# A change to a kernel

A Trainium2 kernel in raw Bass. Each change is traced through the code before it is run; then its result is given, and at the end why.

## The inputs

From the reference program:

~~~python
D_MODEL = 1024
BATCH = 1
SEQ = 256
DEPTH = 1
HEAD_DIM = 64
BRANCH_WIDTH = D_MODEL // 2
N_BRANCHES = 4
N_HEADS = BRANCH_WIDTH // HEAD_DIM
SSM_HEADS = N_HEADS
SSM_GROUPS = 2
SSM_STATE = 128
SSM_CONV = 4
SSM_CHUNK = 256
SSM_BC = SSM_GROUPS * SSM_STATE
SSM_CONV_DIM = BRANCH_WIDTH + 2 * SSM_BC
MOBA_BLOCK = 256
MOBA_TOPK = 3
MOBA_Q_CHUNK = 64
FOX_Q_BLOCK = 128
SWA_WINDOW = 128
SWA_KV_HEADS = 2
REL_BUCKETS = 32
REL_MAX_EXACT = REL_BUCKETS // 2
REL_MAX_DISTANCE = 1024
N_BIAS_HEADS = 2 * N_HEADS
D_FF = 256 * math.ceil(8 * D_MODEL / 3 / 256)
NORM_EPS = 1e-6
SPLIT_SIZES = (
    BRANCH_WIDTH,
    SSM_CONV_DIM,
    SSM_HEADS,
    3 * BRANCH_WIDTH,
    3 * BRANCH_WIDTH,
    N_HEADS,
    BRANCH_WIDTH,
    2 * SWA_KV_HEADS * HEAD_DIM,
    N_BRANCHES * D_MODEL,
)
D_IN_PROJ = sum(SPLIT_SIZES)
SPLIT_POINTS = [int(v) for v in np.cumsum(SPLIT_SIZES)[:-1]]
CHUNK = 64
Q_BLOCK = 128
N_MIX_HEADS = D_MODEL // HEAD_DIM
RWKV_DECAY_LORA = 64
def setup_inputs(seed=0):
    out = dict(first_inputs(seed))
    for name, value in second_inputs(seed + 1).items():
        if name != "x":
            out[name + "_2"] = value
    return out
def setup_inputs(seed=0):
    import zlib
    import numpy as np
    out = dict(_drawn_inputs(seed))
    spreads = {}
    factors = {'conv_b': 3.3,
     'sinks': 2.795,
     'rwkv_w2_2': 6.622,
     'rwkv_a0_2': 4.159,
     'rwkv_k_k_2': 118.866,
     'rwkv_k_a_2': 3.15,
     'rwkv_gn_g_2': 15.496,
     'rwkv_gn_b_2': 39.949,
     'mla_q_norm_g_2': 8.0,
     'mla_kv_norm_g_2': 8.0,
     'mla_q_qk_g_2': 8.0,
     'mla_k_qk_g_2': 8.0,
     'gdn_o_norm_g_2': 13.124,
     'ln_ffn_g_2': 3.564,
     'rwkv_r_k_2': 4.069}
    for name, (base, spread) in spreads.items():
        noise = np.random.default_rng([zlib.crc32(name.encode()), seed]).standard_normal(out[name].shape)
        drawn = base * np.exp(spread * noise) if base else spread * noise
        out[name] = jnp.asarray(drawn.astype(out[name].dtype))
    for name, factor in factors.items():
        out[name] = (out[name] * factor).astype(out[name].dtype)
    return out
~~~

## The kernel

This version passes the check below. Parts that the changes do not touch are left out, as marked.

~~~python
from contextlib import ExitStack
import concourse.bass as bass
from concourse import mybir
F32 = mybir.dt.float32
F32R = mybir.dt.float32r
I32 = mybir.dt.int32
ALU = mybir.AluOpType
ACT = mybir.ActivationFunctionType
AX_X = mybir.AxisListType.X
P = 128
S = 256
TT = S // P
D = 1024
KD = D // P
# ... lines 15 to 61 left out
PARAMS = [("norm_mix", 8), ("norm_ffn", 8), ("ln_mix", 8), ("ln_ffn", 8), ("conv_w", 32), ("conv_b", 8),
# ... lines 63 to 91 left out
def norm_fills(n):
    return [(("norm", n, b), 4 + b) for b in range(4)]
# ... lines 94 to 139 left out
def build(nc, x, weights, params, params2, consts, tables, rel_bias, norm_final, positions, table_dram, out):
    with ExitStack() as ctx:
# ... lines 142 to 144 left out
        def sem(name):
            if name not in sems:
                sems[name] = ctx.enter_context(nc.semaphore(name))
            return sems[name]
# ... lines 149 to 156 left out
        X = sb("X", [P, TT, D])
        HN = placed("HN", [P, TT, D])
        HT = placed("HT", [P, KD, S])
        PRM = sb("PRM", [P, NP1])
        CST = sb("CST", [P, NC])
        NF = sb("NF", [P, D])
# ... lines 163 to 172 left out
        ARENA = placed("ARENA", [P, 26112])
        OVER_HT, OVER_HN = over("OVER_HT", "HT", 0, [KD, S]), over("OVER_HN", "HN", 0, [KD, S])
        MIX_LOW = over("MIX_LOW", "ARENA", 17408, [KD, S])
        FIRST_HIGH, FIRST_LOW = over("FIRST_HIGH", "BIAS", 0, [KD, S]), over("FIRST_LOW", "BIAS", KD * S, [KD, S])
        IN2_HIGH, IN2_LOW = over("IN2_HIGH", "ARENA", 11008, [KD, S]), over("IN2_LOW", "ARENA", 13056, [KD, S])
# ... lines 178 to 185 left out
        OWN_PARTS = {("down1", 5, 0): (over("DOWN1_HIGH", "HT", 0, [PIECE]), over("DOWN1_LOW", "ARENA", 22016, [PIECE])),
                     ("down2", 7, 1): (over("DOWN2_HIGH", "HT", 0, [PIECE]), over("DOWN2_LOW", "HN", 0, [PIECE])),
                     ("branch", 0, 1): (over("BRANCH_HIGH", "ARENA", 14336, [PIECE]), over("BRANCH_LOW", "HT", 0, [PIECE])),
# ... lines 189 to 198 left out
        def prm(name, j=0, n=1):
            a = PCOL[name][0] + j
            return PRM[:, a:a + n]
# ... lines 202 to 227 left out
        HEAD_BIAS = HT
# ... lines 229 to 263 left out
        LATE_ROWS, HEADS = NF[:, 512:896], NF[:, 896:992]
# ... lines 265 to 274 left out
        YM = NF[:, 0:512].rearrange("p (t w) -> p t w", t=TT)
        YT2 = HT
        HF2 = area(24576, 2, 512)
        BK = [ctx.enter_context(nc.psum_tensor(f"bank{i}", [P, 512], F32)) for i in range(8)]
        def bank_of(name):
            return BK[FILLS[FILL_AT[name]][1]]
        def job_bank(job):
            return BK[JOB_AT[job] % 4]
        def fill_arrived(eng, name):
            eng.wait_ge(sem("fills_written"), FILL_AT[name] + 1)
            return bank_of(name)
        def fill_out(ins, name):
            ins.then_inc(sem(f"fill_out{FILLS[FILL_AT[name]][1]}"), 1)
        def wait_fill_out(eng, name):
            f = FILL_AT[name]
            eng.wait_ge(sem(f"fill_out{FILLS[f][1]}"), FILL_USES[f] + 1)
# ... lines 291 to 337 left out
                eng.wait_ge(sem("fills_written"), FILL_AT[kind, 3] + 1)
# ... lines 339 to 362 left out
        def _(sp):
            for k, (kind, i, width) in enumerate(CHUNKS):
# ... lines 365 to 380 left out
                if k == 2:
                    sp.dma_start(NF[:, :], norm_final).then_inc(sem("late_in"), 16)
                    sp.dma_start(POS[:, :], positions).then_inc(sem("late_in"), 16)
                sp.dma_start(rings[k % NRING][:, 0:width], src).then_inc(sem(f"weights_in{k % NRING}"), 16)
            for b in range(4):
                wait_fill_out(sp, ("down2", b))
                tt, dc = divmod(b, 2)
                sp.dma_start(out[0, tt * P:(tt + 1) * P, dc * 512:(dc + 1) * 512],
                             X[:, tt, dc * 512:(dc + 1) * 512]).then_inc(sem("out_stored"), 16)
# ... lines 390 to 410 left out
        def _(pe):
# ... lines 412 to 433 left out
                ins.then_inc(sem("fills_written"), 1)
# ... lines 435 to 447 left out
            def product_f(o, w, a, n=P):
                for k in range(KD):
                    wait_operand(k)
                    ins = pe.matmul(o, w[:, k, a:a + n], HT[:, k, :], start=(k == 0), stop=(k == KD - 1))
                return ins
            def norm_transposes(n):
                banks = []
                for b in range(4):
                    banks.append(open_fill(("norm", n, b)))
# ... lines 457 to 467 left out
                            ins.then_inc(sem("fills_written"), 1)
                state["operand"] = ("norm", n)
# ... lines 470 to 733 left out
            def down(kind, high, low, nk, ready, fills):
                o = [bank_of((fills, b)) for b in range(4)]
# ... lines 736 to 744 left out
                for c in range(nk // 2 - 2):
                    for k in range(2):
                        ready(2 * c + k)
                        for b in range(4):
                            ins = part(c, k, b)
                    ins.then_inc(sem(kind + "_pieces_read"), 1)
                ready(nk - 1)
                for b in range(4):
                    for c in (nk // 2 - 2, nk // 2 - 1):
                        for k in range(2):
                            ins = part(c, k, b)
                    close_fill(ins)
            def last_mix_transposes():
                pe.wait_ge(sem("mixed_by_dve"), 3)
                mix_transposes((2, 3))
            state["operand"] = ("mix_T",)
            t_half("out1", 0, 0, OVER_HT, MIX_LOW, between=last_mix_transposes)
            t_half("out1", 0, 1, OVER_HT, MIX_LOW)
            t_jobs_split("out1", 1, OVER_HT, MIX_LOW)
            norm_transposes(1)
            for i in range(FF1_CHUNKS):
                f_jobs_split("ffn1", i)
            down("down1", HID1_HIGH, HID1_LOW, FF1_KT, lambda t: pe.wait_ge(sem("hidden_split"), t // 2 + 1), "down1")
            norm_transposes(2)
            stream2 = (IN2_HIGH, IN2_LOW)
            w = split_piece("in2", 0, 0)
            o = open_job(("in2", 0, 0))
            for t in range(2):
                ins = product3(o[:, t * S:(t + 1) * S], [[part[:, k, t * P:(t + 1) * P] for k in range(KD)] for part in w],
                               [[part[:, k, :] for k in range(KD)] for part in stream2])
            close_job(ins)
            w = split_piece("in2", 0, 1)
            o = open_job(("in2", 0, 1))
            product3(o[:, 0:S], [[part[:, k, 0:P] for k in range(KD)] for part in w],
                     [[part[:, k, :] for k in range(KD)] for part in stream2])
            for tt in range(TT):
                ins = product3(o[:, S + tt * ROPE:S + (tt + 1) * ROPE],
                               [[part[:, k, tt * P:(tt + 1) * P] for k in range(KD)] for part in stream2],
                               [[part[:, k, P:P + ROPE] for k in range(KD)] for part in w])
            close_job(ins)
# ... lines 785 to 790 stand in the diff
                    for t in tiles:
                        ins = pe.matmul(o[:, 2 * n + tt:2 * n + tt + 1], SQM[:, t, tt * P:(tt + 1) * P], ones[:, 0:1],
                                        start=(t == tiles[0]), stop=(t == tiles[-1]))
            close_fill(ins)
            for tt in range(TT):
                o = open_fill(("mla_q", tt))
                for t in range(2):
                    ins = pe.matmul(o[:, 0:MH * QK], CQF[:, t, tt * P:(tt + 1) * P],
                                    prm2("uq", t * 384, 384), start=(t == 0), stop=(t == 1))
                close_fill(ins)
            for tt in range(TT):
                o = open_fill(("mla_kv", tt))
                close_fill(pe.matmul(o[:, :], CQF[:, 2, tt * P:(tt + 1) * P], prm2("ukv", 0, 512),
                                     start=True, stop=True))
            f_job_split("in2", 1, 1, *stream2)
            def tile_slots(names):
                for name, tiles in zip(names, ((0, 1), (2,))):
                    o = open_fill(name)
                    for n, t in enumerate(tiles):
                        yield o[:, n * S:(n + 1) * S], t, t == tiles[-1]
            def head_sums(names, src, ready, count):
                pe.wait_ge(sem(ready), count)
                for o, t, last in tile_slots(names):
                    ins = pe.matmul(o, prm2("blockones", 0, P), src[:, t, :], start=True, stop=True)
# ... lines 815 to 821 stand in the diff
                for j, t in enumerate(tiles):
                    for pb, o in zip((0, HD), banks):
                        ins = pe.matmul(o[:, j * S:(j + 1) * S], prm2("w2a2", t * P, P)[pb:pb + HD, :],
                                        LO[pb:pb + HD, 0, :], start=True, stop=True)
                        if t == tiles[-1]:
                            close_fill(ins)
            w = chunk("in2", 3, KD, 396)
            o = open_job(("in2", 3, 0))
            for t in range(2):
                ins = product_f(o[:, t * S:(t + 1) * S], w, t * P)
            close_job(ins)
            pe.wait_ge(sem("lora_by_dve"), 1)
            for o, t, last in tile_slots([("rw_g", 0), ("rw_g", 1)]):
                ins = pe.matmul(o, prm2("g2", t * P, P), LO[:, 1, :], start=True, stop=True)
                if last:
                    close_fill(ins)
            def row_sums(o, src):
                for c in range(2):
                    for t in range(3):
                        ins = pe.matmul(o[32 * c:32 * c + 32, :], HEADS[:, 32 * t:32 * t + 32], src[:, t, c * P:(c + 1) * P],
                                        start=(t == 0), stop=(t == 2))
                return ins
            pe.wait_ge(sem("rw_squares"), 1)
            pe.wait_ge(sem("heads_by_pool"), 1)
            pe.wait_ge(sem("selectors_by_act"), 1)
            close_fill(row_sums(open_fill(("kk_ss",))[:, 0:P], T3))
            close_job(product_f(open_job(("in2", 3, 1))[:, 0:S], w, 2 * P))
            o = open_job(("in2", 3, 2))
            for k in range(KD):
                for t, pb in enumerate((0, 32)):
                    ins = pe.matmul(o[pb:pb + RH, 0:S], w[:, k, 384 + RH * t:384 + RH * (t + 1)], HT[:, k, :],
                                    start=(k == 0), stop=(k == KD - 1))
            close_job(ins)
            pe.wait_ge(sem("mla_qk_ready"), 1)
            for n, src in enumerate((QM, KM)):
                for b in range(2):
                    o = open_fill(("mla_T", 2 * n + b))
                    for j in range(2):
                        for tt in range(TT):
                            ins = pe.transpose(o[0:QK, j * S + tt * P:j * S + (tt + 1) * P],
# ... lines 862 to 1195 left out
            def x_transposes(dc):
                for tt in range(TT):
                    wait_job_out(pe, ("out2", dc, tt))
                for b in (2 * dc, 2 * dc + 1):
                    o = open_fill(("norm", 3, b))
                    for j in range(2):
                        for tt in range(TT):
                            k = 2 * b + j
                            ins = pe.transpose(o[:, j * S + tt * P:j * S + (tt + 1) * P],
                                               X[:, tt, k * P:(k + 1) * P], ident)
# ... lines 1206 to 1213 left out
            state["operand"] = ("norm", 3)
# ... lines 1215 to 1232 left out
        def conv_weights(n):
            if n < 8:
                return [prm("conv_w", 8 * tap + n) for tap in range(4)], prm("conv_b", n)
# ... lines 1236 to 1250 left out
        def _(act):
            for tt in range(TT):
                act.dma_start(X[:, tt, :], x[0, tt * P:(tt + 1) * P, :]).then_inc(sem(f"x{tt}_in"), 16)
# ... lines 1254 to 1263 left out
            def half_squares(m, tt, dc):
# ... lines 1265 to 1274 left out
                act.activation(junk, X[:, tt, cols], ACT.Square, accum_out=HALF_SUMS[:, 0, tt, dc:dc + 1])\
# ... lines 1276 to 1291 left out
            def scale_second(m):
                act.wait_ge(sem("token_scales"), 2 * TOKEN_NORMS[m] + 2)
                src, scale = (HN, TWO_SCALES[:, 1, 1:2]) if m == 2 else (X, RSTD[:, 1:2])
                act.activation(HN[:, 1, 512:D], src[:, 1, 512:D], ACT.Copy, scale=scale).then_inc(sem("hn1_second"), 1)
            def split_high(k):
# ... lines 1297 to 1313 left out
                act.activation(like_source(piece_parts(k)[0], k), piece_source(k), ACT.Copy).then_inc(sem("pieces_high"), 1)
            def norm_gains(n, banks=range(4)):
                gain = [prm("norm_mix", 0, 8), prm("norm_ffn", 0, 8), prm("ln_mix", 0, 8), prm("ln_ffn", 0, 8)][n]
                high = (FIRST_HIGH, OVER_HT, IN2_HIGH, OVER_HT)[n]
                for b in banks:
                    o = fill_arrived(act, ("norm", n, b))
                    for j in range(2):
                        k = 2 * b + j
                        ins = act.activation(high[:, k, :], o[:, j * S:(j + 1) * S], ACT.Copy, scale=gain[:, k:k + 1])
                    ins.then_inc(sem("operand_high"), 1)
            def stage(job, reader):
# ... lines 1325 to 1329 left out
                act.activation(staged(job), o[:, :], ACT.Copy)
                return o
            stage_readers = []
            def gate_high(p):
# ... lines 1334 to 1340 left out
                act.activation(high, src, ACT.Copy).then_inc(sem("gate_high"), 1)
            def conv_tap(n, release=True):
# ... lines 1343 to 1352 left out
                else:
                    ins = act.activation(ACC[:, n % 2, :], src, ACT.Copy, scale=w[3])
# ... lines 1355 to 1367 left out
            def take(job, dst, scale=1.0):
                o = job_arrived(act, job)
                job_out(act.activation(dst, o[:, :], ACT.Copy, scale=scale), job)
            def take_fill(name, dst, n, scale=1.0, rows=P):
                o = fill_arrived(act, name)
                fill_out(act.activation(dst, o[0:rows, 0:n], ACT.Copy, scale=scale), name)
# ... lines 1374 to 1382 left out
            for tt in range(TT):
                act.wait_ge(sem(f"x{tt}_in"), 16)
                act.activation(HN[:, tt, :], X[:, tt, :], ACT.Square, accum_out=SUMSQ[:, tt:tt + 1])\
# ... lines 1386 to 1396 left out
            act.activation(EALOG[0:NH, :], prm("a_log")[0:NH, :], ACT.Exp).then_inc(sem("a_ready"), 1)
# ... lines 1398 to 1413 left out
            def exps(u):
# ... lines 1415 to 1427 left out
                if br == 3:
                    act.activation(ESINK[:, u % 2, :], NEGM[:, u % 2, :], ACT.Exp, bias=prm("sinks", h))
# ... lines 1430 to 1433 left out
            def take_probs_T(u):
# ... lines 1435 to 1439 left out
                act.activation(PT_[:, u % 2, :], probsT_bank(u)[:, 0:384], ACT.Copy).then_inc(sem("probsT_by_act"), 1)
# ... lines 1441 to 1465 left out
            def y_high(i):
                if i == 0:
                    wait_gate_piece_used(act, 30)
                    for b in range(2):
                        o = fill_arrived(act, ("y_T", 0, b))
                        for j in range(2):
                            ins = act.activation(YT_HIGH[0][:, 2 * b + j, :], o[:, j * S:(j + 1) * S], ACT.Copy,
                                                 scale=prm("ssm_norm", 2 * b + j))
# ... lines 1474 to 1480 left out
                act.activation(flat(YT_HIGH[i % 2]), flat(YB[i]), ACT.Copy).then_inc(sem("y_high"), 1)
# ... lines 1482 to 1489 left out
            def mix_high(banks):
                for b in banks:
                    o = fill_arrived(act, ("mix_T", b))
                    act.activation(flat(OVER_HT[:, 2 * b:2 * b + 2, :]), o[:, :], ACT.Copy)\
                        .then_inc(sem("operand_high"), 1)
            for i in range(4):
                split_high(PIECE_AT["branch", i, 0] + 2)
                if i == 3:
                    mix_high((0, 1))
                split_high(PIECE_AT["branch", i, 0] + 3)
                if i < 2:
                    y_high(i + 2)
            mix_high((2, 3))
            out1 = PIECE_AT["out1", 0, 0]
            warm_root()
            for k in range(out1 + 2, out1 + 4):
                split_high(k)
            for tt in range(TT):
                half_squares(1, tt, 0)
            split_high(out1 + 4)
            for tt in range(TT):
                half_squares(1, tt, 1)
                token_root(1, tt)
            scale_second(1)
            norm_gains(1)
            split_high(out1 + 5)
            for c in range(FF1_CHUNKS):
                k = PIECE_AT["ffn1", c, 0]
                split_high(k + 2)
                o = job_arrived(act, ("ffn1", c, 0))
                if c >= 2:
                    wait_job_out(act, ("ffn1", c - 2, 1))
                act.activation(SG[:, c % 2, :], o[:, :], ACT.Tanh, scale=0.5).then_inc(sem("ffn_tanh"), 1)
                split_high(k + 3)
                act.wait_ge(sem("hidden_ready"), c + 1)
                act.activation(flat(HID1_HIGH[:, 2 * c:2 * c + 2, :]), HF1[:, c % 2, :], ACT.Copy)\
                    .then_inc(sem("hidden_high"), 1)
            in2 = PIECE_AT["in2", 0, 0]
            warm_root()
            for k in range(PIECE_AT["down1", 0, 0] + 2, in2 + 1):
                split_high(k)
            for tt in range(TT):
                for dc in range(2):
                    half_squares(2, tt, dc)
                token_root(2, tt)
# ... lines 1535 to 1540 stand in the diff
            for t in range(2):
                act.activation(CQF[:, t, :], o[:, t * S:(t + 1) * S], ACT.Copy, scale=prm2("q_norm", t))
# ... lines 1543 to 1549 stand in the diff
            act.wait_ge(sem("angles_ready"), 1)
            act.activation(SIN[:, :, :], SIN[:, :, :], ACT.Sin)
            act.activation(COS[:, :, :], COS[:, :, :], ACT.Sin).then_inc(sem("sincos_ready"), 1)
            act.activation(EALOG[0:RH, :], prm2("g_alog")[0:RH, :], ACT.Exp).then_inc(sem("a_ready"), 1)
            split_high(in2 + 3)
            o = job_arrived(act, ("in2", 0, 1))
            act.activation(CQF[:, 2, :], o[:, 0:S], ACT.Copy, scale=prm2("kv_norm"))
            act.activation(SQM[:, 2, :], o[:, 0:S], ACT.Square)
            job_out(act.activation(flat(KR), o[:, S:S + TT * ROPE], ACT.Copy), ("in2", 0, 1))
            warm_root()
            def shift_tiles(i, j, tiles):
                shifts[0] += 1
                o = job_arrived(act, ("in2", i, j))
                k = len(stage_readers)
                act.wait_ge(sem(stage_readers[k - 2][0]), stage_readers[k - 2][1])
                stage_readers.append(("shift_by_dve", shifts[0]))
                n = len(tiles) * S
                act.activation(STG[:, k % 2, 0:n], o[:, 0:n], ACT.Copy)
                for n, rt in enumerate(tiles):
                    ins = act.activation(RZ[:, rt, :], o[:, n * S:(n + 1) * S], ACT.Copy, scale=one_minus_mu[:, rt:rt + 1])
                job_out(ins, ("in2", i, j))
            shifts = [0]
            root(1, LATENT[:, :, :], LATENT[:, :, :], "latent_means", "latent_roots")
            split_high(in2 + 4)
            act.wait_ge(sem("latents_ready"), 1)
            for tt in range(TT):
                o = fill_arrived(act, ("mla_q", tt))
                fill_out(act.activation(flat(QM[:, tt * MH:(tt + 1) * MH, :]), o[:, 0:MH * QK], ACT.Copy,
                                        scale=LATENT[:, 0, tt:tt + 1]), ("mla_q", tt))
            shift_tiles(1, 0, (0, 1))
            split_high(in2 + 5)
            shift_tiles(1, 1, (2, 3))
            root(1, QKSS, QKSS, "qk_means", "qk_roots")
            act.wait_ge(sem("shift_by_dve"), 1)
            act.activation(LO[0:HD, 0, :], LO[0:HD, 0, :], ACT.Tanh)
            act.activation(LO[:, 1, :], LO[:, 1, :], ACT.Tanh, scale=0.5).then_inc(sem("lora_by_act"), 1)
            shift_tiles(2, 0, (4, 5))
            shift_tiles(2, 1, (6, 7))
            for n, (dst, bias, tiles) in enumerate(((LW, "w0", (0, 1)), (A3, "a0", (0, 1)), (LW, "w0", (2,)), (A3, "a0", (2,)))):
                o = fill_arrived(act, ("lora", n))
# ... lines 1590 to 1651 left out
            for g in range(6):
# ... lines 1653 to 1658 left out
                act.activation(STRICT["rw"][:, 2 * g:2 * g + 2, :], o[:, :, 1, :], ACT.Copy).then_inc(sem("strict_by_act"), 1)
                fill_out(act.activation(MB[:, 2 * g:2 * g + 2, :], o[:, :, 0, :], ACT.Copy), ("by_b", g))
# ... lines 1661 to 1665 left out
            def inverse(fam, part, after=None):
# ... lines 1667 to 1673 left out
                for g in range(3):
                    o = fill_arrived(act, (fam, "p", LEVELS - 1, g))
                    fill_out(act.activation(flat(PMC[HD:P, 4 * g:4 * g + 4, :]), o[HD:P, 0:256], ACT.Copy),
# ... lines 1677 to 1679 left out
                act.activation(VD[fam][HD:P, :, :], UM[fam][HD:P, :, :], ACT.Copy).then_inc(sem("halves_by_act"), 1)
                for g in range(3):
                    o = fill_arrived(act, (fam, "tt", LEVELS - 1, g))
                    fill_out(act.activation(flat(VD[fam][0:HD, 4 * g:4 * g + 4, :]), o[0:HD, 0:256], ACT.Copy, scale=-1.0),
                             (fam, "tt", LEVELS - 1, g))
            def rwkv_between(lv):
# ... lines 1686 to 1688 left out
                elif lv == 5:
# ... lines 1690 to 1694 left out
                    for q in range(2):
                        half = slice(q * HD, (q + 1) * HD)
                        ins = act.activation(CORNERS[half], GAT[half, :, half], ACT.Copy)
                    ins.then_inc(sem("corners_by_act"), 1)
                elif lv == 6:
                    for n in range(6):
                        o = fill_arrived(act, ("gkk", n))
                        ins = act.activation(flat(STRICT["gd"][:, 2 * n:2 * n + 2, :]), o[:, 0:2 * P], ACT.Copy)
                        fill_out(ins, ("gkk", n))
            def delta_between(lv):
                if lv == 2:
                    take_fill(("sa", 1), SA[:, 1, :], 384)
                elif lv == 4:
                    act.activation(OVER_HN[:, 3:5, :], YT2[:, 3:5, :], ACT.Copy).then_inc(sem("y2_high"), 1)
            def delta_after(lv):
# ... lines 1710 to 1718 left out
                elif lv == 5:
                    act.wait_ge(sem("y2_ready"), 1)
                    act.activation(OVER_HN[:, 0:3, :], YT2[:, 0:3, :], ACT.Copy).then_inc(sem("y2_high"), 1)
# ... lines 1722 to 1734 left out
            for t in range(3):
                act.wait_ge(sem("y2_ready"), 2 + t)
                act.activation(OVER_HN[:, 5 + t, :], YT2[:, 5 + t, :], ACT.Copy).then_inc(sem("y2_high"), 1)
# ... lines 1738 to 1745 left out
            def hidden2_high(q):
                act.wait_ge(sem("hidden_ready"), FF1_CHUNKS + q + 1)
                act.activation(flat(HID2_HIGH[:, 2 * q:2 * q + 2, :]), HF2[:, q % 2, :], ACT.Copy)\
# ... lines 1749 to 1762 left out
        def _(dve):
# ... lines 1764 to 1772 left out
            def token_scale(m, tt):
# ... lines 1774 to 1789 left out
                else:
                    ins = dve.reciprocal(RSTD[:, tt:tt + 1], RMS[:, tt:tt + 1])
                    src, scale = X, RSTD[:, tt:tt + 1]
# ... lines 1793 to 1807 left out
            def norm_gains(n, banks=range(4)):
                gain = [prm("norm_mix", 0, 8), prm("norm_ffn", 0, 8), prm("ln_mix", 0, 8), prm("ln_ffn", 0, 8)][n]
                high, low = {0: (FIRST_HIGH, FIRST_LOW), 2: (IN2_HIGH, IN2_LOW)}.get(n, (OVER_HT, OVER_HN))
                for b in banks:
                    operand_high_arrived()
                    o = fill_arrived(dve, ("norm", n, b))
# ... lines 1814 to 1818 left out
                    fill_out(ins, ("norm", n, b))
# ... lines 1820 to 1855 left out
            dve.tensor_scalar(prm("conv_w", 0, 32), prm("conv_w", 0, 32), 0.5, None, ALU.mult)
            dve.tensor_scalar(prm("conv_b", 0, 8), prm("conv_b", 0, 8), 0.5, None, ALU.mult)
            dve.tensor_scalar(NSINK, prm("sinks", 0, 8), -1.0, None, ALU.mult)
# ... lines 1859 to 1885 left out
            dve.tensor_scalar(SPX[:, 0:S], o[0:NH, 0:S], prm("dt_bias")[0:NH, :], None, ALU.add)
            job_out(dve.tensor_scalar(SPX[:, S:2 * S], o[32:32 + NH, 0:S], prm("forget_bias")[32:32 + NH, :], -1.0,
# ... lines 1888 to 1909 left out
            for tt in range(TT):
# ... lines 1911 to 1914 left out
                fill_out(dve.tensor_tensor(dst[1], src, bc(prm("d_skip", 0, NH).unsqueeze(2), [P, NH, HD]), ALU.mult),
# ... lines 1916 to 2012 left out
            def y_low(i):
                if i == 0:
                    for b in range(2):
                        o = fill_arrived(dve, ("y_T", 0, b))
                        dve.wait_ge(sem("y_high"), b + 1)
                        for j in range(2):
                            k = 2 * b + j
                            ins = dve.scalar_tensor_tensor(out=YT_LOW[0][:, k, :], in0=o[:, j * S:(j + 1) * S],
                                                           scalar=prm("ssm_norm", k), in1=YT_HIGH[0][:, k, :].bitcast(F32),
# ... lines 2022 to 2047 left out
            def mix_low(banks):
                for b in banks:
                    operand_high_arrived()
                    fill_out(dve.tensor_tensor(flat(MIX_LOW[:, 2 * b:2 * b + 2, :]), bank_of(("mix_T", b))[:, :],
# ... lines 2052 to 2068 left out
            def add_to_x(o, tt, dc, scale):
                xs = X[:, tt, dc * 512:(dc + 1) * 512]
# ... lines 2071 to 2076 left out
                    split_low(PIECE_AT["out1", 0, 0] + k)
                for tt in range(TT):
                    add_out("out1", dc, tt, 0.5)
                    if dc:
                        token_scale(1, tt)
            norm_gains(1)
            split_low(PIECE_AT["ffn1", 0, 1])
            def hidden_low(high, low, tiles, src, n):
                dve.wait_ge(sem("hidden_high"), n + 1)
                dve.tensor_tensor(flat(low[:, tiles, :]), src, flat(high[:, tiles, :]).bitcast(F32), ALU.subtract)\
                    .then_inc(sem("hidden_split"), 1)
            def hidden1_low(c):
                hidden_low(HID1_HIGH, HID1_LOW, slice(2 * c, 2 * c + 2), HF1[:, c % 2, :], c)
            for c in range(FF1_CHUNKS):
                split_low(PIECE_AT["ffn1", c, 0] + 2)
                dve.wait_ge(sem("ffn_tanh"), c + 1)
                sg = SG[:, c % 2, :]
                job_out(dve.scalar_tensor_tensor(out=sg, in0=sg, scalar=1.0, in1=job_bank(("ffn1", c, 0))[:, :],
                                                 op0=ALU.add, op1=ALU.mult), ("ffn1", c, 0))
                if c:
                    hidden1_low(c - 1)
                wait_job_out(dve, ("ffn1", c, 0))
                o = job_arrived(dve, ("ffn1", c, 1))
                dve.tensor_tensor(HF1[:, c % 2, :], sg, o[:, :], ALU.mult).then_inc(sem("hidden_ready"), 1)
                dve.wait_ge(sem("hidden_ready"), c + 1)
                dve.sem_inc(sem(f"job_out{JOB_AT['ffn1', c, 1] % 4}"), 1)
                split_low(PIECE_AT["ffn1", c, 0] + 3)
            hidden1_low(c)
            in2 = PIECE_AT["in2", 0, 0]
            for k in range(PIECE_AT["down1", 0, 0] + 2, in2 + 1):
                split_low(k)
            dve.wait_ge(sem("late_in"), 32)
            for b in range(4):
                tt, dc = divmod(b, 2)
                cols = slice(dc * 512, (dc + 1) * 512)
                o = fill_arrived(dve, ("down1", b))
                fill_out(add_to_x(o, tt, dc, 0.5), ("down1", b))
                wait_fill_out(dve, ("down1", b))
                dve.tensor_tensor(HN[:, tt, cols], X[:, tt, cols], NF[:, cols], ALU.mult).then_inc(sem("x_gained"), 1)
                if dc:
# ... lines 2117 to 2122 stand in the diff
                link(dve.tensor_scalar(prm2(name, 0, n), prm2(name, 0, n), f, None, ALU.mult))
            dve.tensor_scalar(one_minus_mu[:, :], prm2("mu", 0, 11), -1.0, 1.0, ALU.mult, ALU.add)\
                .then_inc(sem("params2_ready"), 1)
            link(dve.tensor_copy(POSF, POS[:, :]))
            for tt in range(TT):
                link(dve.tensor_scalar(SIN[:, tt, :], prm2("inv_freq", 0, 16), POSF[:, tt:tt + 1], None, ALU.mult))
            turns, ang = flat(COS), flat(SIN)
            link(dve.tensor_scalar(turns, ang, 0.15915494309189535, ROUND, ALU.mult, ALU.add))
            link(dve.tensor_scalar(turns, turns, -ROUND, None, ALU.add))
            for part in (TWO_PI_A, TWO_PI_B, TWO_PI_C):
                link(dve.scalar_tensor_tensor(out=ang, in0=turns, scalar=-part, in1=ang, op0=ALU.mult, op1=ALU.add))
            link(dve.tensor_scalar(ang, ang, 3.1415925, -3.1415925, ALU.min, ALU.max))
            link(dve.scalar_tensor_tensor(out=turns, in0=ang, scalar=-1.0, in1=ang, op0=ALU.mult, op1=ALU.max))
            dve.tensor_scalar(turns, turns, -1.0, 1.5707963267948966, ALU.mult, ALU.add)\
                .then_inc(sem("angles_ready"), 1)
            def shift_tiles(i, j, tiles):
                wait_job_out(dve, ("in2", i, j))
                o = STG[:, STAGED["in2", i, j] % 2, :]
                for n, rt in enumerate(tiles):
                    z = RZ[:, rt, 1:S]
                    ins = dve.scalar_tensor_tensor(out=z, in0=o[:, n * S:(n + 1) * S - 1], scalar=prm2("mu", rt), in1=z,
                                                   op0=ALU.mult, op1=ALU.add)
                ins.then_inc(sem("shift_by_dve"), 1)
            def squares(m, dst, name):
                dve.tensor_tensor(dst[:, :, :], m[:, :, :], m[:, :, :], ALU.mult).then_inc(sem(name), 1)
            def means(names, dst, scale, eps, done):
                for name, a, b in zip(names, (0, 2), (2, 3)):
                    o = fill_arrived(dve, name)
                    ins = dve.tensor_scalar(flat(dst[:, a:b, :]), o[:, 0:(b - a) * S], scale, eps, ALU.mult, ALU.add)
                    fill_out(ins, name)
                    wait_fill_out(dve, name)
                dve.sem_inc(sem(done), 1)
            split_low(in2 + 2)
            split_low(in2 + 3)
            o = fill_arrived(dve, ("mla_ss",))
            dve.tensor_scalar(LATENT[:, 0, :], o[:, 0:2], 1.0 / 256, EPS, ALU.mult, ALU.add)
            fill_out(dve.tensor_scalar(LATENT[:, 1, :], o[:, 2:4], 1.0 / 128, EPS, ALU.mult, ALU.add), ("mla_ss",))
            wait_fill_out(dve, ("mla_ss",))
            dve.sem_inc(sem("latent_means"), 1)
            dve.wait_ge(sem("latent_roots"), 1)
# ... lines 2163 to 2228 left out
            o = job_arrived(dve, ("in2", 3, 2))
            link(dve.tensor_copy(GAX, o[32:32 + RH, 0:S]))
            dve.tensor_scalar(GAX, GAX, prm2("g_dtb")[0:RH, :], None, ALU.add)
            job_out(dve.tensor_copy(BETA, o[0:RH, 0:S]), ("in2", 3, 2))
            wait_job_out(dve, ("in2", 3, 2))
            dve.sem_inc(sem("beta_in"), 1)
            def delta_rule_rows(u):
                if u == NU:
                    dve.wait_ge(sem("beta_tanh"), 1)
                    dve.tensor_scalar(BETA, BETA, 0.5, 0.5, ALU.mult, ALU.add)
                    dve.scalar_tensor_tensor(out=GSPT, in0=GAX, scalar=-1.0, in1=GAX, op0=ALU.mult, op1=ALU.min)\
                        .then_inc(sem("sp_minus_abs"), 1)
                elif u == NU + 1:
                    dve.wait_ge(sem("sp_exp"), 2)
                    dve.tensor_scalar(GSPT, GSPT, 1.0, None, ALU.add).then_inc(sem("sp_exp1"), 1)
                elif u == NU + 2:
                    dve.wait_ge(sem("sp_ln"), 2)
                    link(dve.scalar_tensor_tensor(out=GAX, in0=GAX, scalar=0.0, in1=GSPT, op0=ALU.max, op1=ALU.add))
                    dve.wait_ge(sem("a_ready"), 2)
                    link(dve.tensor_scalar(GLOG, GAX, EALOG[0:RH, :], -1.0, ALU.mult, ALU.mult))
                    for c in range(2):
                        ins = dve.tensor_tensor_scan(GCUM[:, c * P:(c + 1) * P], ones[0:RH, 0:P],
                                                     GLOG[:, c * P:(c + 1) * P], 0.0, ALU.mult, ALU.add)
                    ins.then_inc(sem("gdn_cumulated"), 1)
                elif u == NU + 3:
                    dve.wait_ge(sem("gdn_cumulated"), 1)
                    high = DECAY_PARTS[0:RH, 0:S]
                    link(dve.tensor_copy(high, GCUM))
                    dve.tensor_tensor(DECAY_PARTS[32:32 + RH, 0:S], GCUM, high.bitcast(F32), ALU.subtract)\
                        .then_inc(sem("gdn_parts"), 1)
            def key_factors():
                wait_fill_out(dve, ("kk_ss",))
                dve.reciprocal(KROWS, KROWS).then_inc(sem("norm_rows"), 1)
                for t in range(3):
                    ins = dve.tensor_scalar(T3[:, t, :], A3[:, t, :], -1.0, prm2("k_a", t), ALU.add, ALU.mult)
                link(ins)
                link(dve.scalar_tensor_tensor(out=flat(K3), in0=flat(T3), scalar=1.0, in1=flat(K3), op0=ALU.add,
                                              op1=ALU.mult))
                for t in range(3):
# ... lines 2268 to 2274 stand in the diff
                if u > NU:
                    conv_taps(u - NU + 7)
                    conv_out(u - NU + 7)
                if u > NU:
                    finish_head(u - 1)
                delta_rule_rows(u)
                if u == NU:
                    key_factors()
            for name, a, b in ((("kk_r", 0), 0, 2), (("kk_r", 1), 2, 3)):
                o = fill_arrived(dve, name)
                fill_out(dve.tensor_tensor(flat(KK[:, a:b, :]), flat(KK[:, a:b, :]), o[:, 0:(b - a) * S], ALU.mult), name)
                wait_fill_out(dve, name)
            dve.tensor_tensor(A3[:, :, :], KK[:, :, :], A3[:, :, :], ALU.mult)
            dve.wait_ge(sem("decay_exp"), 1)
            dve.tensor_tensor(KK[:, :, :], KK[:, :, :], E3[:, :, :], ALU.mult).then_inc(sem("alpha_ready"), 1)
            conv_taps(12)
            dve.wait_ge(sem("decay_exp"), 3)
            dve.tensor_tensor(A3[:, :, :], A3[:, :, :], E3[:, :, :], ALU.mult).then_inc(sem("rw_factors"), 1)
            conv_taps(13)
            conv_out(12)
            conv_out(13)
            conv_taps(14)
            for name, a, b in ((("bonus", 0), 0, 2), (("bonus", 1), 2, 3)):
                o = fill_arrived(dve, name)
                fill_out(dve.tensor_tensor(flat(BON[:, a:b, :]), o[:, 0:(b - a) * S], flat(V3[:, a:b, :]), ALU.mult),
                         name)
            conv_taps(15)
            conv_out(14)
            conv_out(15)
            conv_taps(16)
            dve.wait_ge(sem("gg_tanh"), 1)
            job_out(dve.scalar_tensor_tensor(out=GGT[:, 0, :], in0=GGT[:, 0, :], scalar=1.0,
                                             in1=job_bank(("in2", 6, 0))[:, S:2 * S], op0=ALU.add, op1=ALU.mult),
                    ("in2", 6, 0))
            conv_out(16)
            eyes = bc(EYES.unsqueeze(1), [P, 4, HD])
            dve.wait_ge(sem("selectors_by_act"), 1)
            at = prm2("levels", P, 4 * P).rearrange("p (l w) -> p l w", l=4)
            dve.transpose(at[:, :, HD:P], at[:, :, 0:HD]).then_inc(sem("masks_turned"), 1)
# ... lines 2314 to 2351 left out
            def rwkv_between(lv):
                if lv == 1:
                    for tt in range(TT):
                        dve.tensor_scalar(X[:, tt, :], X[:, tt, :], TWO_SCALES[:, tt, 0:1], None, ALU.mult)
# ... lines 2356 to 2527 left out
            for b in range(4):
                o = fill_arrived(dve, ("down2", b))
                fill_out(add_to_x(o, b // 2, b % 2, RSTD[:, b // 2:b // 2 + 1]), ("down2", b))
        @block.gpsimd
        def _(pool):
            for value, eps in zip((1e-6, 64e-5), SMALL):
                ins = pool.memset(eps, value)
            ins.then_inc(sem("eps_ready"), 1)
            pool.wait_ge(sem("first_weights_in"), 16)
            pool.wait_ge(sem("first_high"), 1)
            (high, low), src = piece_parts(0), piece_source(0)
            pool.tensor_tensor(low[:, 0:4, :], src[:, 0:4, :], high[:, 0:4, :].bitcast(F32), ALU.subtract)\
                .then_inc(sem("first_low_by_pool"), 1)
            wait_fill_out(pool, ("table",))
            pool.dma_start(table_dram, PT_[0:2 * NH, 0, :].unsqueeze(1).to_broadcast([2 * NH, P, 384])).then_inc(sem("table_stored"), 16)
            pool.wait_ge(sem("table_stored"), 16)
            def load_bias(n):
                row, heads, at, used = BIAS_LOADS[n]
                if used:
                    pool.wait_ge(sem("scores_read"), used)
                diagonal = bass.AP(tensor=table_dram.tensor, offset=table_dram.offset + row * P * 384 + P - 1,
                                   ap=[[383, P], [P * 384, heads], [1, S]])
                pool.dma_start(HEAD_BIAS[:, at:at + heads, :], diagonal).then_inc(sem(f"bias_in{n}"), 16)
            load_bias(0)
            wait_fill_out(pool, ("cb", 0))
            wait_fill_out(pool, ("cb", 1))
            for u, (br, h) in enumerate(UNITS):
                if br == 0:
                    pool.wait_ge(sem("probs_ready"), u + 1)
                    pool.wait_ge(sem("heads_written"), group(u))
                    pool.tensor_tensor(PT_[:, u % 2, :], PB_[:, u % 2, :], CB[:, h // 4, :], ALU.mult)\
                        .then_inc(sem("mix_by_pool"), 1)
            for n in range(1, 5):
                load_bias(n)
            for i in range(1, 4):
                for j in range(4 if i < 3 else 1):
                    dc, tt = divmod(j, 2)
                    n = 4 * i + j - 4
                    wait_job_out(pool, ("branch", i, j))
                    mix = HN[:, tt, dc * 512:(dc + 1) * 512]
# ... lines 2568 to 2586 stand in the diff
                ins = pool.tensor_copy(HEADS[:, 34 * t:34 * t + 2],
                                       prm2("blockones", 0, P).rearrange("p (h w) -> p h w", h=2)[:, :, 0])
            ins.then_inc(sem("heads_by_pool"), 1)
            last = prm2("levels", 6 * P, HD)
            pool.memset(last, 0.0).then_inc(sem("masks_by_pool"), 1)
            for n, q in enumerate((0, HD)):
                pool.wait_ge(sem("masks_by_pool"), n + 1)
                pool.memset(last[q:q + 32, 32:HD], 1.0).then_inc(sem("masks_by_pool"), 1)
            pool.wait_ge(sem("masks_by_pool"), 3)
            pool.wait_ge(sem("rw_squares"), 2)
            pool.wait_ge(sem("decay_exp"), 3)
            pool.tensor_tensor(K3[:, :, :], K3[:, :, :], E3[:, :, :], ALU.mult)
            pool.tensor_tensor(R3[:, :, :], R3[:, :, :], GM[:, :, :], ALU.mult).then_inc(sem("factors_by_pool"), 1)
            pool.wait_ge(sem("factors_by_pool"), 1)
            pool.wait_ge(sem("masks_turned"), 1)
            def masks(fam, lv):
                for g in range(3):
                    if lv > 2:
                        fill_arrived(pool, (fam, "p", lv - 2, g))
                    elif fam == "gd":
                        fill_arrived(pool, ("rw", "p", 4, g))
                    pool.tensor_tensor(AIN[lv % 2][:, 4 * g:4 * g + 4, :], STRICT[fam][:, 4 * g:4 * g + 4, 0:HD],
                                       level_mask(lv), ALU.mult).then_inc(sem("masked_by_pool"), 1)
            pool.wait_ge(sem("strict_by_act"), 6)
            for lv in range(1, LEVELS - 1):
                masks("rw", lv)
            for g in range(6):
                wait_fill_out(pool, ("by_b", g))
            pool.tensor_tensor(MB[:, :, :], MB[:, :, :], prm2("incl", 0, P).unsqueeze(1).to_broadcast([P, NM, P]),
                               ALU.mult).then_inc(sem("b_masked"), 1)
            pool.wait_ge(sem("corners_by_act"), 1)
            for lv, first in enumerate((UMG, VDG)):
                pool.tensor_tensor(first[:, :, :], CORNERS[:, :, :], level_mask(lv, NM), ALU.mult)\
                    .then_inc(sem("first_masks_by_pool"), 1)
            pool.wait_ge(sem("first_masks_by_pool"), 2)
            strict = STRICT["gd"]
            for g in range(3):
                fill_arrived(pool, ("rw", "p", 5, g))
                wait_fill_out(pool, ("gkk", 2 * g + 1))
                pool.tensor_tensor(AIN[1][:, 4 * g:4 * g + 4, :], strict[:, 4 * g:4 * g + 4, 0:HD],
# ... lines 2627 to 2638 left out
def kernel(**inputs):
# ... lines 2640 to 2682 left out
    p1 = {"norm_mix": cols(a["norm_mix"][0]), "norm_ffn": cols(a["norm_ffn"][0]), "ln_mix": cols(a["ln_mix_g_2"][0]),
# ... lines 2684 to 2719 left out
    after = np.where(key >= t, 0.0, NEG)
# ... lines 2721 to 2740 left out
~~~

## The check

Each version is built for the chip and then run in the instruction-level simulator with its race detector on. The run must end, and the outputs must be finite and agree with the reference within bounds. A version can fail by a data race, a semaphore race, a deadlock, NaN or inf, wrong values, a read of memory that it has not written, or a refusal by the build. The simulator fills memory that was never written with NaN and refuses most reads of bytes that still belong to an earlier tile.

## Change 1, to the kernel above

~~~diff
--- before.py
+++ after.py
@@ -785,6 +785,7 @@
             f_job_split("in2", 1, 0, *stream2)
             wait_job_out(pe, ("in2", 0, 0))
             wait_job_out(pe, ("in2", 0, 1))
+            pe.wait_ge(sem("stream_by_act"), 1)
             o = open_fill(("mla_ss",))
             for n, tiles in enumerate(((0, 1), (2,))):
                 for tt in range(TT):
@@ -815,7 +816,6 @@
                     if last:
                         close_fill(ins)
             f_jobs_split("in2", 2, *stream2)
-            pe.wait_ge(sem("stream_by_pool"), 1)
             pe.wait_ge(sem("lora_by_act"), 1)
             for n, tiles in enumerate(((0, 1), (2,))):
                 banks = open_halves(("lora", 2 * n), ("lora", 2 * n + 1))
@@ -1535,6 +1535,10 @@
             scale_second(2)
             norm_gains(2)
             split_high(in2 + 1)
+            for k in range(KD):
+                o = fill_arrived(act, ("norm", 2, k // 2))
+                ins = act.activation(HT[:, k, :], o[:, k % 2 * S:(k % 2 + 1) * S], ACT.Copy, scale=prm("ln_mix", k))
+            ins.then_inc(sem("stream_by_act"), 1)
             split_high(in2 + 2)
             act.wait_ge(sem("params2_in"), 16)
             o = job_arrived(act, ("in2", 0, 0))
@@ -1543,7 +1547,7 @@
             job_out(act.activation(flat(SQM[:, 0:2, :]), o[:, :], ACT.Square), ("in2", 0, 0))
             act.wait_ge(sem("params2_ready"), 1)
             rows, levels = prm2("pair_rows", 0, 384), prm2("levels", 0, LEVELS * P).rearrange("p (l w) -> p l w", l=LEVELS)
-            act.wait_ge(sem("residual_by_pool"), TT)
+            act.wait_ge(sem("residual_scaled"), TT)
             act.activation(LATE_ROWS[0:32, :], rows[HD:HD + 32, :], ACT.Copy)
             act.activation(LATE_ROWS[32:HD, :], rows[0:32, :], ACT.Copy)
             act.activation(levels[HD:P, 0:5, 0:HD], levels[HD:P, 0:5, HD:P], ACT.Copy).then_inc(sem("selectors_by_act"), 1)
@@ -2117,6 +2121,8 @@
                     token_scale(2, tt)
             norm_gains(2)
             split_low(in2 + 1)
+            for tt in range(TT):
+                dve.tensor_tensor(X[:, tt, :], X[:, tt, :], NF[:, :], ALU.mult).then_inc(sem("residual_scaled"), 1)
             dve.wait_ge(sem("params2_in"), 16)
             for name, n, f in (("w0", 3, 0.5), ("a0", 3, 0.5), ("g_conv", 36, 0.5), ("o_norm", 1, 0.5),
                                ("q_qk", QK, QK ** -0.5)):
@@ -2268,7 +2274,7 @@
                     ins = dve.scalar_tensor_tensor(out=T3[:, t, :], in0=R3[:, t, :], scalar=prm2("r_k", t), in1=K3[:, t, :],
                                                    op0=ALU.mult, op1=ALU.mult)
                 ins.then_inc(sem("rw_squares"), 1)
-            dve.wait_ge(sem("residual_by_pool"), TT)
+            dve.wait_ge(sem("residual_scaled"), TT)
             for u in range(NU, NU + MH + 1):
                 if u < NU + MH:
                     bias_scores(u)
@@ -2568,19 +2574,13 @@
                     if i > 1:
                         pool.wait_ge(sem("mixed_by_pool"), n - 3)
                     pool.tensor_tensor(mix, mix, TMP[:, n % 2, :], ALU.add).then_inc(sem("mixed_by_pool"), 1)
-            for b in range(4):
-                wait_fill_out(pool, ("norm", 2, b))
-            for tt in range(TT):
-                pool.tensor_tensor(X[:, tt, :], X[:, tt, :], NF[:, :], ALU.mult).then_inc(sem("residual_by_pool"), 1)
-            pool.tensor_tensor(HT[:, :, :], IN2_HIGH[:, :, :].bitcast(F32), IN2_LOW[:, :, :].bitcast(F32), ALU.add)\
-                .then_inc(sem("stream_by_pool"), 1)
             wait_job_out(pool, ("in2", 0, 1))
             for tt in range(TT):
                 pool.tensor_copy(KM[:, tt * MH:(tt + 1) * MH, NOPE:QK],
                                  KR[:, tt, :].unsqueeze(1).to_broadcast([P, MH, ROPE]))\
                     .then_inc(sem("key_rope_by_pool"), 1)
             pool.wait_ge(sem("params2_in"), 16)
-            pool.wait_ge(sem("residual_by_pool"), TT)
+            pool.wait_ge(sem("residual_scaled"), TT)
             pool.memset(HEADS, 0.0).then_inc(sem("heads_zeroed"), 1)
             pool.wait_ge(sem("heads_zeroed"), 1)
             for t in range(3):
~~~

### Trace

1. Hunks in order.
 - PE: a wait `stream_by_act` >= 1 is added before `open_fill(("mla_ss",))`.
 - PE: the wait `stream_by_pool` before the lora matmuls goes.
 - ACT: a new loop over k = 0..7 reads the four ("norm", 2, b) banks again and writes `HT[:, k, :]`; its last instruction increments `stream_by_act`.
 - ACT: the wait before the `LATE_ROWS` writes is renamed to `residual_scaled`.
 - DVE: two multiplies scale `X[:, tt, :]` by `NF`, each incrementing `residual_scaled`.
 - DVE: the later wait is renamed.
 - Pool: four `wait_fill_out`, two X multiplies and the HT add go; the wait before the `HEADS` memset is renamed.

2. Is HT complete before it is read? The loop does k = 0 (bank 4, columns 0..255), k = 1 (bank 4, columns 256..511), k = 4 (bank 6, columns 0..255), k = 7 (bank 7, columns 256..511). `norm_fills` gives `4 + b`, and `k // 2` is b. All eight [P, S] slices are written. ACT's queue is strict FIFO per the Trainium skill's PSUM page, so the increment on k = 7 finishes after the others. PE waits for 1 before mla_ss, and `product_f` on `HT` for chunk ("in2", 3) comes later in PE program order. The moved wait is earlier than the old one, so no reader loses cover.

3. Are the values the same? The old sum was `IN2_HIGH + IN2_LOW`, the split of the bank times its gain. `norm_gains` entry 2 is `prm("ln_mix", 0, 8)`; the new scale is `prm("ln_mix", k)`, the same column. The product in fp32 equals the old sum up to rounding. An ACT read of PSUM with a [P, 1] scale and an SBUF output is legal.

4. Could HT still be in use when ACT writes it? HT held the `ffn1` operand, and a `down1` piece in `DOWN1_HIGH`. PE reads both before `norm_transposes(2)`, and ACT waits on `fills_written` for those transposes. Matmuls complete in program order, so PE's reads are over. DVE's use of the high piece to make its low part precedes PE's use of that low part. Some other entries of the overlay table are left out. The printed users are closed.

5. Could PE refill a norm bank before ACT's second read? DVE's `norm_gains` does `fill_out(ins, ("norm", n, b))` after its own read, so the bank is formally free while ACT has yet to read it again. Between `norm_transposes(2)` and mla_ss PE opens only jobs, `open_job(("in2", 0, 0))`, `("in2", 0, 1)` and ("in2", 1, 0), and `job_bank` is `JOB_AT[job] % 4`, banks 0..3. The first new fill is mla_ss, now behind `stream_by_act`. Every later fill is behind it too.

6. Can ACT and DVE be in one bank together? The Trainium skill's PSUM page says that reads against reads on one bank and quadrant collide. In `norm_gains`, DVE reads bank 4+b only after ACT's `operand_high` for b. ACT's second read of bank 4 follows all four of its first reads and `split_high(in2 + 1)`. No printed line makes it wait for DVE's `fill_out`. The overlap would need DVE still at the bank that ACT is reading again, such as bank 4 when ACT is at k = 0, or bank 7 when ACT is at k = 6. DVE handles a bank with two 256-column operations, as ACT does, and the new loop starts after a whole piece has been copied; the lag would have to be about four banks plus that copy. Two reads change no data. The place is unordered on the printed lines, but an actual meeting is unlikely; the waits inside `split_high` are left out. This remains open.

7. Does the DVE scaling of X disturb a reader? ACT's `half_squares(2, tt, dc)` reads X, and its sums feed `token_root`, whose result `token_scale(2, tt)` takes on DVE before `norm_gains(2)`. `scale_second(2)` reads HN, not X. DVE wrote X in `add_to_x` and waited with `wait_fill_out(dve, ("down1", b))` for b = 0..3. The first multiply therefore has all writers done, and `NF` is in after `late_in` >= 32.

8. Are the NF overwrites ordered? ACT's writes to `LATE_ROWS` and Pool's memset of `HEADS` both wait for `residual_scaled` >= 2. One engine increments it 1 then 2, once per tt, so only both increments meet the wait. The later DVE wait for 2 also orders X for DVE's own later uses.

9. Does Pool lose an ordering? Without the removed block it goes from the mix additions to `wait_job_out(pool, ("in2", 0, 1))`. That release comes from ACT after PE's in2 products, which need the norm operand, so the first KM write still stands behind the norm stage.

10. Can the waits form a cycle? PE stops for `stream_by_act`; ACT reaches it after `norm_gains(2)` and `split_high(in2 + 1)`, both needing only earlier work. The DVE multiplies wait for nothing from PE's mla_ss. ACT's `residual_scaled` wait needs DVE's `norm_gains(2)`, whose `operand_high` increments ACT has already issued. `split_high(in2 + 2)` stands after the new loop, and PE's job that needs it can run while ACT proceeds. No cycle appears, and no printed waiter on the two removed semaphores remains.

11. Forecast: the riskiest access is ACT's second read of banks 4..7 after DVE has released them. Against PE it is closed by `pe.wait_ge(sem("stream_by_act"), 1)`; against DVE it is a read beside a read, far apart in the schedule. If a failure comes, it is a bank conflict there. A pass is somewhat more likely.

Verdict before the run: it passes the check (chance of passing: 62 in 100).

### Result

The version failed with a data race.

~~~text
PsumBankConflict: PSUM bank conflict (core 0): DVE READ(bank4) and the earlier Activation READ(bank4) both use PSUM bank 4, partitions 0-31, and nothing orders them: the earlier instruction is Activation instruction #334 and engine DVE is only synchronized with Activation instructions through #325.
Prior Instruction I-8097 : ACT Activation wait:S[fills_written]>=25 out=[dt.float32@HT_set+256:[[2048, 128], [1, 256]]] in=[dt.float32@bank4_set+256:[[512, 128], [1, 256]], 0, dt.float32@PRM_set+17:[[95, 128], [1, 1]], 0] func=ActivationFunctionType.Copy 
Current Instruction I-9612 : DVE TensorScalarPtr wait:S[fills_written]>=25 out=[dt.float32r@IN2_LOW_61_set:[[2048, 128], [1, 256]]] in=[dt.float32@bank4_set:[[512, 128], [1, 256]], dt.float32@PRM_set+16:[[95, 128], [1, 1]], dt.float32@IN2_HIGH_60_set:[[2048, 128], [1, 256]]] op0=AluOpType.mult reverse0=False op1=AluOpType.subtract reverse1=False apply_transpose=False is_tensor_scalar_addr=False is_scalar_tensor_tensor=True is_tensor_tensor_scan=False negate_second_output=False 
~~~

## Trying a fix

Step 6 found this. Activation #334 is the new loop's k = 1 (`bank4_set+256`, `PRM_set+17`); the DVE read is b = 0, j = 0, synchronized only through #325. `wait_fill_out` on ACT per bank supplies the missing order, before PE's existing gate on refills.

~~~diff
--- before.py
+++ after.py
@@ -1537,4 +1537,5 @@
             split_high(in2 + 1)
             for k in range(KD):
+                wait_fill_out(act, ("norm", 2, k // 2))
                 o = fill_arrived(act, ("norm", 2, k // 2))
                 ins = act.activation(HT[:, k, :], o[:, k % 2 * S:(k % 2 + 1) * S], ACT.Copy, scale=prm("ln_mix", k))
~~~

Each second ACT read now follows DVE's last read of that bank. DVE's `norm_gains(2)` needs only fills and `operand_high` increments that ACT has already issued, so no wait cycle appears. Later releases of banks 4 to 7 follow PE's `stream_by_act` wait, so they stand after the new waits. What remains is a conflict in left-out lines, such as an unseen user of HT, X or KM that relied on Pool's removed waits. Chance of passing: 86 in 100.

The patched version passed the check.

The run confirms that ordering ACT's second read after DVE's release clears the reported conflict; the patched version was not run on a chip. The patch cures the fault and keeps the whole change. It gives up the overlap of ACT's second read of a bank with DVE's work on that bank. The `fill_arrived` that stays adds no order of its own, since DVE's release already follows the fill.

## Why change 1 failed

The Trainium skill's PSUM page and the message give the rule: two engines on one bank and quadrant need an order, reads included. Before the change ACT read each norm bank once, ahead of DVE, and Pool built `HT` from SBUF after four `wait_fill_out`.

That page measured ScalarE and VectorE reads colliding on trn2, with error 1004 and mostly wrong data in the readers, so on a chip both readers could take wrong values whenever the two overlap. That overlap on a chip is not run.

The trace in hindsight. Step 6 found the place and then discounted it. It wrote that "No printed line makes it wait for DVE's `fill_out`", which is the fault, but judged that "an actual meeting is unlikely" from an estimated lag. The check asks for an order, not for a meeting in time. The lag itself was assumed; in the simulator DVE's read of columns 0..255 of bank 4 came after ACT's k = 1 read.

Step 6 also claimed "Two reads change no data". The PSUM page it cites says otherwise: colliding readers mostly get wrong data.

Before the run, comparing `fill_arrived` (`fills_written`) with `wait_fill_out` (`fill_out`) in the printed helpers pointed to the missing order. The first waits on PE, the second on the engine that releases the bank, here DVE. The waits inside `split_high` are left out, so the printed lines alone could not rule out an order there; the message shows that nothing ordered the two reads.

Step 5 correctly noticed that DVE's release does not cover ACT's second read, but tested only PE's refill. Step 11 named the right access, then closed it by distance in the schedule.

To carry over. When a change adds a second read of a PSUM bank on another engine, look for a semaphore that orders it with the other reader: a fill-arrived wait orders it only with the writer, and on trn2 two engines reading one bank and quadrant at the same time collide.
